# A change to a kernel

A Trainium2 kernel in raw Bass. Each change is traced through the code before it is run; then its result is given, and at the end why.

## The inputs

From the reference program:

~~~python
D_MODEL = 1024
BATCH = 1
SEQ = 256
DEPTH = 2
MIX_WIDTH = D_MODEL
HEAD_DIM = 64
ATTN_WIDTH = D_MODEL // 2
N_Q_HEADS = ATTN_WIDTH // HEAD_DIM
N_KV_HEADS = N_Q_HEADS // 4
KV_WIDTH = N_KV_HEADS * HEAD_DIM
WINDOW = 128
BLOCK = 128
ROPE_THETA = 500000.0
ROPE_DIM = HEAD_DIM // 4
CONV_WIDTH = D_MODEL // 4
CONV_K = 3
POOL_WIDTH = D_MODEL // 4
POOL_WINDOWS = (2, 4, 8, 16)
POOL_GROUP = POOL_WIDTH // len(POOL_WINDOWS)
IN_WIDTH = ATTN_WIDTH + 2 * KV_WIDTH + 3 * CONV_WIDTH + POOL_WIDTH
IN_SPLITS = (ATTN_WIDTH,
             ATTN_WIDTH + KV_WIDTH,
             ATTN_WIDTH + 2 * KV_WIDTH,
             ATTN_WIDTH + 2 * KV_WIDTH + CONV_WIDTH,
             ATTN_WIDTH + 2 * KV_WIDTH + 2 * CONV_WIDTH,
             ATTN_WIDTH + 2 * KV_WIDTH + 3 * CONV_WIDTH)
PEER_HEADS = 8
PEER_NKEYS = 128
PEER_EXPERTS = PEER_NKEYS * PEER_NKEYS
PEER_QDIM = 256
PEER_TOPK = 16
PEER_CHUNK = 128
EPS = 1e-6
MASK_VALUE = -1e30
RMS_EPS = 1e-6
Q_BLOCK = 128
def setup_inputs(seed=0):
    out = dict(first_inputs(seed))
    for name, value in second_inputs(seed + 1).items():
        if name != "x":
            out[name + "_2"] = value
    return out
def setup_inputs(seed=0):
    import zlib
    import numpy as np
    out = dict(_drawn_inputs(seed))
    spreads = {}
    factors = {'norm1_g': 3.192,
     'norm2_g': 20.043,
     'q_norm_g': 8.0,
     'k_norm_g': 8.0,
     'attn_sink': 8.0,
     'mla_q_norm_2': 5.907,
     'mla_kv_norm_2': 2.963,
     'pool_scale': 2.942,
     'rel_bias_2': 3.349,
     'norm_mix_post_2': 6.021,
     'norm_mlp_pre_2': 5.667,
     'norm_mlp_post_2': 6.268,
     'diff_lambda_2': 6.849,
     'diff_subln_2': 8.0}
    for name, (base, spread) in spreads.items():
        noise = np.random.default_rng([zlib.crc32(name.encode()), seed]).standard_normal(out[name].shape)
        drawn = base * np.exp(spread * noise) if base else spread * noise
        out[name] = __import__('jax').numpy.asarray(drawn.astype(out[name].dtype))
    for name, factor in factors.items():
        out[name] = (out[name] * factor).astype(out[name].dtype)
    return out
~~~

## The kernel

This version passes the check below. Parts that the changes do not touch are left out, as marked.

~~~python
from contextlib import ExitStack
import numpy as np
import concourse.bass as bass
from concourse import mybir
F32 = mybir.dt.float32
F32R = mybir.dt.float32r
I32 = mybir.dt.int32
U32 = mybir.dt.uint32
ALU = mybir.AluOpType
ACT = mybir.ActivationFunctionType
X = mybir.AxisListType.X
P = 128
D = 1024
S = 256
T = S // P
KD = D // P
# ... lines 17 to 19 left out
HD = 64
QW, KVW, CW, PW = 512, 128, 256, 256
QKH = (QW + KVW) // HD
PH, PK = 8, 16
NKEYS = 128
# ... lines 25 to 36 stand in the diff
QR, KVR = 256, 128
FF = 4096
NB = 3
# ... lines 40 to 51 left out
class Ring:
    def __init__(self, full, free, uses, per_full=1):
        self.full, self.free, self.per_full = full, free, per_full
        self.at, self.per, self.base, self.nth = {}, {}, {}, {}
# ... lines 56 to 73 left out
    def full_at(self, block, l, name, more=0):
        return self.full[self.buf(block, name)], (self.count(block, l, name) + more) * self.per_full
    def emptied_at(self, block, l, name):
        return self.free[self.buf(block, name)], self.count(block, l, name) + 1
# ... lines 78 to 81 left out
class Signal:
    def __init__(self, sem, a=0, b=0, step=1, primed=0):
        self.sem, self.step, self.primed = sem, step, primed
        self.per = {"a": a, "b": b}
        self.base = {"a": 0, "b": DEPTH * a}
    def at(self, block, l, k):
        return self.sem, (self.base[block] + l * self.per[block] + k) * self.step + self.primed
    def two_before(self, block, l, k):
        return self.sem, self.base[block] + l * self.per[block] + k
class Region:
    def __init__(self, tensor, start=0):
        self.t, self.at = tensor, start
    def take(self, *shape):
        n = int(np.prod(shape))
        v = self.t[:, self.at:self.at + n]
        self.at += n
        if len(shape) == 2:
            v = v.rearrange("p (a b) -> p a b", a=shape[0])
        elif len(shape) == 3:
            v = v.rearrange("p (a b c) -> p a b c", a=shape[0], b=shape[1])
        elif len(shape) == 4:
            v = v.rearrange("p (a b c d) -> p a b c d", a=shape[0], b=shape[1], c=shape[2])
        return v
def spread(ap, axis, n):
    v = ap.unsqueeze(axis)
    shape = list(v.shape)
    shape[axis] = n
    return v.broadcast_to(shape)
# ... lines 110 to 125 left out
TURNS = {
# ... lines 127 to 140 left out
PACK_AT = {}
# ... lines 142 to 161 left out
def two_blocks(nc, io, out):
    ctx = ExitStack()
    with ctx:
        def sem(name):
            return ctx.enter_context(nc.semaphore(name))
        def sb(name, shape, dt=F32):
            return ctx.enter_context(nc.sbuf_tensor(name, shape, dt))
        acc = ctx.enter_context(nc.psum_tensor("acc", [P, 2, 4, S], F32))
        prob_ps = ctx.enter_context(nc.psum_tensor("prob_ps", [P, 2, 512], F32))
        turn_ps = ctx.enter_context(nc.psum_tensor("turn_ps", [P, 2, 512], F32))
        gate_ps = acc[:].rearrange("p b n s -> p b (n s)")
# ... lines 173 to 175 left out
        turns = Ring([sem("turn_full0"), sem("turn_full1")], [sem("turn_free0"), sem("turn_free1")], TURNS)
# ... lines 177 to 181 left out
        gains_in = Signal(sem("gains_in"), a=2, step=16)
        piece_in = [sem(f"piece_in{p}") for p in range(4)]
        bias_row_in = sem("bias_row_in")
        ada_used, ada_sum = sem("ada_used"), sem("ada_sum")
        ada_out, ada_kept = sem("ada_out"), sem("ada_kept")
        htr_hi = Signal(sem("htr_hi"), a=1)
        htr_lo = Signal(sem("htr_lo"), a=1)
# ... lines 189 to 194 left out
        params = Signal(sem("params"), a=12, b=5, step=16)
        post_gains = Signal(sem("post_gains"), b=3, step=16)
        up_weights = Signal(sem("up_weights"), b=4, step=16)
# ... lines 198 to 201 left out
        pre_gain = Signal(sem("pre_gain"), b=1, step=16)
# ... lines 203 to 212 left out
        top_ready = Signal(sem("top_ready"), a=1)
        top_exp = Signal(sem("top_exp"), a=1)
        wq_half, pq_half = Signal(sem("wq_half"), a=4), Signal(sem("pq_half"), a=4)
# ... lines 216 to 223 stand in the diff
        act_rows = Signal(sem("act_rows"), a=S // TOKG)
        gates_full = Signal(sem("gates_full"), a=S // TOKG, primed=2)
        gates_kept = Signal(sem("gates_kept"), a=S // TOKG, primed=2)
# ... lines 227 to 232 left out
        u_in = [Signal(sem(f"u_in{q}"), a=NKEYS // PLACES, step=16) for q in range(PLACES)]
        v_in = [Signal(sem(f"v_in{q}"), a=NKEYS // PLACES, step=16) for q in range(PLACES)]
# ... lines 235 to 256 left out
        passed = {e: sem(f"passed_{e}") for e in ("sp", "pe", "dve", "pool")}
        x = sb("x", [P, T, D])
        ident = sb("ident", [P, P])
        iota = sb("iota", [P, P])
        small = sb("small", [P, 1024])
        with ExitStack() as first:
            arena, slab, hT = (first.enter_context(nc.sbuf_tensor(n, shape, F32)) for n, shape in
                               (("arena", [P, ARENA]), ("slab", [P, 2, 4096]), ("hT", [P, KD, S])))
        with ExitStack() as second:
            def half(name, shape, dt=F32R):
                return second.enter_context(nc.sbuf_tensor(name, shape, dt))
            half("beside_gates", [P, NKEYS * S + D + 2 * S], F32)
            hTr = half("hTr", [P, 2, KD, S])
# ... lines 270 to 275 left out
        sr = Region(small)
# ... lines 277 to 279 left out
        row_at, row_part, col_part = sr.take(PK), sr.take(PK), sr.take(PK)
# ... lines 281 to 289 left out
        conv_w = sr.take(2, 3)
        pool_s = sr.take(2)
        lamc = sr.take(2)
        ldot = sr.take(2)
        lexp = sr.take(2)
        neglam = sr.take(1)
        cT, csg, cac = sr.take(8), sr.take(8), sr.take(8)
# ... lines 297 to 308 stand in the diff
        hn = ra.take(T, D)
        z = ra.take(T, D)
        qT = ra.take(4, S)
# ... lines 312 to 339 left out
        rb = Region(arena, 8192 + 2048)
        scores = rb.take(T, 16, NKEYS)
        pqT = rb.take(2, 4, S)
        top_v = rb.take(T, 2 * PH, PK)
        top_i = rb.take(T, 2 * PH, PK)
        top_f = rb.take(T, 2 * PH, PK)
# ... lines 346 to 367 stand in the diff
        bn = rd.take(T, D)
        wpre, wpost, wmpre, wmpost = rd.take(D), rd.take(D), rd.take(D), rd.take(D)
        subln = rd.take(P)
        cqg, ckvg = rd.take(QR), rd.take(KVR)
        dlam = rd.take(4, HD)
        bias = rd.take(8, T, S)
# ... lines 374 to 399 left out
        with ExitStack() as third:
            def place(name, *shape, dt=F32R):
                return third.enter_context(nc.sbuf_tensor(name, [P, *shape], dt))
# ... lines 403 to 435 left out
        def group(block, g):
            if block == "a":
                return dict(q=lambda hh, t: qT[64 * hh:64 * hh + 64, g, t * P:t * P + P],
                            k=lambda hh: kT[64 * hh:64 * hh + 64, :],
                            v=lambda hh, kt: z[:, kt, 640 + 64 * hh:704 + 64 * hh], dv=64,
                            scale=HD ** -0.5, mask=lambda hh: window)
            if g < 4:
                return dict(q=lambda hh, t: dqT[64 * hh:64 * hh + 64, g, t * P:t * P + P],
                            k=lambda hh: dkT[64 * hh:64 * hh + 64, g, :],
                            v=lambda hh, kt: dv[:, kt, g * P:g * P + P], dv=128,
                            scale=HD ** -0.5, mask=lambda hh: bias[:, g])
            if g < 6:
                h0 = 2 * (g - 4)
                return dict(q=lambda hh, t: mqT[:, h0 + hh, t * P:t * P + P],
                            k=lambda hh: mkT[:, h0 + hh, :],
                            v=lambda hh, kt: mv[:, kt, (h0 + hh) * P:(h0 + hh) * P + P], dv=128,
                            scale=128 ** -0.5, mask=lambda hh: bias[:, DH + h0 + hh])
            h0 = 2 * (g - 6)
            return dict(q=lambda hh, t: qmT[0:LQ, h0 + hh, t * P:t * P + P],
                        k=lambda hh: kmT[0:LQ, h0 + hh, :],
                        v=lambda hh, kt: kv[:, kt, (h0 + hh) * 128 + NOPE:(h0 + hh) * 128 + 128], dv=64,
                        scale=LQ ** -0.5, mask=lambda hh: causal)
# ... lines 458 to 479 left out
        def packed(block, l, name, n=4096, k=None, width=512):
            src = io[f"pack_{block}"][l][:, PACK_AT[block][name]:PACK_AT[block][name] + n]
# ... lines 482 to 485 left out
            src = src.rearrange("p (k n) -> p k n", k=k)
# ... lines 487 to 576 left out
        def mlp_raw(name, where=slab):
            ks = KD if name.startswith("up") else 4
            v = where[:, slabs.buf("b", name), :]
            return lambda h: v[:, 2048 * h:2048 * h + 2048].rearrange("p (k n) -> p k n", k=ks)
        def mlp_source(name, l):
            src = io["pack_b"][l][:, PACK_AT["b"][name]:PACK_AT["b"][name] + 4096]
# ... lines 583 to 604 left out
        def slabs_b(sp, l):
            for i, name in enumerate(SLABS["b"]):
# ... lines 607 to 615 left out
                if name[:2] in ("up", "dn"):
                    s = MLP.index(name)
                    dst, src = slab_at(name, "b"), mlp_source(name, l)
# ... lines 619 to 650 left out
        def _(pe):
# ... lines 652 to 768 left out
            for l in range(DEPTH):
                def ada_added(s, dst):
                    pe.wait_ge(ada_sum, s + 1)
                    pe.matmul(dst, ones, ada_acc[:, s % 2], start=True, stop=True).then_inc(ada_out, 1)
# ... lines 773 to 866 left out
                pe.wait_ge(*accs.emptied_at("a", l, "pool1"))
                gemm_nat("a", l, "out0", lhs=mixT)
                if l == 0:
                    pe.wait_ge(ada_kept, 4)
# ... lines 871 to 874 left out
                wait_turned("a", l, "h2_2", "h2_3", "keys")
# ... lines 876 to 887 left out
                def route(h):
                    c, odd = divmod(h, 2)
                    use = f"s{c}"
                    pe.wait_ge(*(accs.emptied_at("a", l, f"wq{c}") if odd else pq_half.at("a", l, c + 1)))
# ... lines 892 to 895 left out
                    for t in range(T):
                        for f in range(2):
                            ins = pe.matmul(acc[:, accs.buf("a", use), 2 * odd + t, f * P:f * P + P],
                                            pqT[:, c % 2, 2 * odd + f, t * P:t * P + P], keysT[:, f, :],
# ... lines 900 to 902 left out
                for h in range(PH):
                    if h + 1 < PH:
                        queries(h + 1)
# ... lines 906 to 914 stand in the diff
                    pe.wait_ge(t5_skew, 16 * 16)
                    pe.wait_ge(t5_kept, 1)
                    for h in range(8):
                        if h >= 2:
                            pe.wait_ge(t5_done, h - 1)
                        pe.matmul(prob_ps[:, h % 2, :], flip, skewed[:, h].rearrange("p t s -> p (t s)"),
# ... lines 921 to 954 stand in the diff
                def activations(i, m):
                    pe.wait_ge(*ut_act.at("a", l, i + 1))
                    pe.wait_ge(*ut_dve.at("a", l, i + 1))
                    if not (isinstance(i, int) and i < 2):
# ... lines 959 to 977 left out
                pe.wait_ge(*htr_lo.at("a", l, 1))
                if l == 0:
                    pe.wait_ge(ada_kept, 8)
# ... lines 981 to 992 left out
                else:
# ... lines 994 to 996 left out
                    with pe.Fori(0, 12) as it:
                        for j in range(8):
# ... lines 999 to 1001 left out
                            if j == 5:
                                pe.wait_ge(ada_sum, it + (ADA_START + 1))
                                pe.wait_ge(ada_kept, it + (ADA_START - 1))
                                pe.matmul(turn_ps[:, 0], ones, next_sum, start=True, stop=True).then_inc(ada_out, 1)
# ... lines 1006 to 1011 left out
            for l in range(DEPTH):
# ... lines 1013 to 1073 left out
                for i in range(4):
                    turn("b", l, f"qm{i}", [qn[:, t, (2 * i + c) * LQ:(2 * i + c + 1) * LQ] for c in range(2) for t in range(T)],
                         rows=LQ)
                pe.wait_ge(*qk_ready.at("b", l, 4))
                for i in range(4):
                    turn("b", l, f"km{i}", [kf[:, t, (2 * i + c) * LQ:(2 * i + c + 1) * LQ] for c in range(2) for t in range(T)],
                         rows=LQ)
# ... lines 1081 to 1158 left out
        def keep_turned(eng, block, l, use, dst, rows=P, n=512):
            eng.wait_ge(*turns.full_at(block, l, use))
            src = turn_ps[0:rows, turns.buf(block, use), 0:n]
            if len(dst.shape) == 3:
                src = src.rearrange("p (k s) -> p k s", k=dst.shape[1])
            copy(eng, dst, src).then_inc(turns.free_sem(block, use), 1)
        def copy(eng, dst, src):
            return eng.copy(dst, src) if eng is nc.scalar else eng.tensor_copy(dst, src)
        def keep_probs(eng, block, l, g, i):
            use = f"pt{g}_{i}"
            eng.wait_ge(*probs.full_at(block, l, use))
            dst = pT_of(block)[:, g % 2, 2 * i:2 * i + 2].rearrange("p u k s -> p (u k s)")
# ... lines 1171 to 1197 stand in the diff
            eng.drain()
            eng.tensor_tensor(part, part, where, ALU.add)
            eng.drain()
            eng.tensor_scalar(where, part, ROUND_MAGIC, None, ALU.add)
            eng.drain()
            eng.tensor_scalar(pairs[:, 0, :, ks], where, ROUND_MAGIC, None, ALU.subtract)
# ... lines 1204 to 1210 stand in the diff
            def load(sem, dst, src):
                act.dma_start(dst, src).then_inc(sem, 16)
            def wide(row, n):
                return row.unsqueeze(0).broadcast_to([P, n])
            def keep_acc(block, l, use, *pairs):
                act.wait_ge(*accs.full_at(block, l, use))
                for dst, src in pairs[:-1]:
                    act.copy(dst, src)
                act.copy(*pairs[-1]).then_inc(accs.free_sem(block, use), 1)
# ... lines 1220 to 1242 left out
            act.activation(csg, cT, ACT.Exp, scale=-1.0).then_inc(c_exp, 1)
# ... lines 1244 to 1266 left out
            def ada_copied(s, dst, src):
                act.wait_ge(ada_out, s)
                act.copy(dst, src).then_inc(ada_kept, 1)
            for l in range(DEPTH):
                load(params.sem, keys0, io["peer_keys"][l].rearrange("f k d -> k f d"))
# ... lines 1272 to 1303 left out
                for g in range(4):
                    keep_probs(act, "a", l, g, 0)
                    if g + 2 < 4:
                        act.wait_ge(*turns.full_at("a", l, f"pv{g}"))
                        exps("a", l, g + 2)
                if l == 0:
                    for s in (3, 4):
                        ada_copied(s, mod_flat[:, 512 * ADA_ORDER[s]:512 * ADA_ORDER[s] + 512], prob_ps[:, (s - 1) % 2])
                keep_turned(act, "a", l, "mix0", mixT[:, 0:2])
                if l == 0:
                    for s in (5, 6):
                        ada_copied(s, mod_flat[:, 512 * ADA_ORDER[s]:512 * ADA_ORDER[s] + 512], prob_ps[:, (s - 1) % 2])
                for n in range(GC):
                    x_squares((l, f"x{n}"), [(x[:, t, 512 * n:512 * n + 512], sq[:, n, t:t + 1]) for t in range(T)],
# ... lines 1318 to 1323 stand in the diff
                    act.wait_ge(*(accs.full_at("a", l, use) if odd else wq_half.at("a", l, c + 1)))
                    act.copy(pqT[:, c % 2, 2 * odd:2 * odd + 2], whole("a", use)[:, 2 * odd:2 * odd + 2])\
                        .then_inc(accs.free_sem("a", use) if odd else pq_half.sem, 1)
# ... lines 1327 to 1333 left out
                def candidates(h):
                    act.wait_ge(*lists_ready.at("a", l, h + 1))
                    act.copy(top_f[:, :, 2 * h:2 * h + 2], top_i.bitcast(U32)[:, :, 2 * h:2 * h + 2])
                    for t in range(T):
                        first, second = top_v[:, t, 2 * h], top_v[:, t, 2 * h + 1]
                        for i, at, n in ROWS:
                            act.activation(cand[:, t, h, at:at + n], second[:, 0:n], ACT.Identity, bias=first[:, i:i + 1])
                        ins = act.activation(cand[:, t, h, 56:64], first[:, 8:16], ACT.Identity, bias=second[:, 0:1])
                    ins.then_inc(cand_ready.sem, 1)
# ... lines 1343 to 1347 left out
                wq_kept(0)
                for h in range(PH):
                    if h + 1 < PH:
# ... lines 1351 to 1367 stand in the diff
                    load(t5_saved, bias_dram, skewed.rearrange("p h t s -> p (h t s)"))
                else:
                    candidates(PH - 1)
                act.wait_ge(*top_ready.at("a", l, 1))
# ... lines 1372 to 1414 stand in the diff
                        act.wait_ge(*am_full.at("a", l, i - 1))
                    act.copy(utr[:, m % 2, 0], expert_u[:, m % 2]).then_inc(ut_act.sem, 1)
                def gelu(i, m):
                    act.wait_ge(*am_full.at("a", l, i + 1))
                    if not (isinstance(i, int) and i < 2):
                        act.wait_ge(*wt_ready.at("a", l, i - 1))
                    act.activation(ga[:, m % 2, :], prob_ps[:, m % 2, 0:S], ACT.Gelu).then_inc(gelu_done.sem, 1)
                def v_high(i, m, place):
# ... lines 1423 to 1425 left out
                    act.copy(vr[:, 0], expert_v[:, m % 2]).then_inc(v_hi.sem, 1)
                u_high(0, 0, 0)
                act.wait_ge(*htr_lo.at("a", l, 1))
# ... lines 1429 to 1474 left out
            for l in range(DEPTH):
# ... lines 1476 to 1601 left out
                def slab_high(i):
                    act.wait_ge(*slabs.full_at("b", l, MLP[i]))
                    for u in (2 * i, 2 * i + 1):
# ... lines 1605 to 1612 left out
                        act.copy(mlp_high(u), mlp_raw(MLP[i])(u % 2)).then_inc(mlp_hi.sem, 1)
# ... lines 1614 to 1616 left out
                for g in range(4):
                    act.wait_ge(*turns.full_at("b", l, f"hm_{g}"))
                    act.copy(hm_r[0][:, 2 * g:2 * g + 2].rearrange("p k s -> p (k s)"),
                             turn_ps[:, turns.buf("b", f"hm_{g}"), :]).then_inc(hm_hi.sem, 1)
                for i in range(16):
                    if i < 15:
                        slab_high(i + 1)
                    if i < 8:
# ... lines 1625 to 1628 left out
                        act.activation(relu_b[:, i % 2], whole("b", use), ACT.Relu).then_inc(accs.free_sem("b", use), 1)
# ... lines 1630 to 1632 left out
        def _(pool):
            def inverse_roots(block, l, k, n):
                nc.gpsimd.wait_ge(*var_ready.at(block, l, k))
                nc.gpsimd.tensor_tensor(rstd[:, 0:n], var[:, 0:n], neghalf[:, 0:n], ALU.pow).then_inc(rstd_ready.sem, 1)
            nc.gpsimd.memset(pool_lead, 0.0)
            nc.gpsimd.wait_ge(consts_in, 16 * N_CONSTS)
# ... lines 1639 to 1664 stand in the diff
        @block_.vector
        def _(dve_):
            dve = nc.vector
            def mean_squares(rows, scratch, n, at=0):
                for t in range(T):
                    ins = dve.tensor_tensor_reduce(scratch[:, t], rows[:, t], rows[:, t], 1.0 / n, EPS, ALU.mult,
                                                   ALU.add, var[:, at + t:at + t + 1])
# ... lines 1672 to 1708 left out
            def ada_piece(s, p, pieces, total, row):
                dve.wait_ge(piece_in[p], s * 16 + 16)
# ... lines 1711 to 1717 left out
            def ada_first(s):
                for p in range(4):
                    if p == 0:
                        if s >= 3:
                            dve.wait_ge(ada_out, s - 2)
                        dve.wait_ge(bias_row_in, 16 * s)
                    ada_piece(s, p, start_pieces, ada_acc[:, s % 2], bias_row)
                dve.drain().then_inc(ada_sum, 1)
# ... lines 1726 to 1764 left out
            def attended(block, l, g):
# ... lines 1766 to 1768 left out
                src = turn_ps[:, turns.buf(block, use), :].rearrange("p (u e) -> p u e", u=4)[:, :, 0:dvw]
# ... lines 1770 to 1784 left out
                src = src.rearrange("p (hh t) e -> p hh t e", hh=2)
# ... lines 1786 to 1827 left out
            for l in range(DEPTH):
# ... lines 1829 to 1887 left out
                dve.wait_ge(*accs.emptied_at("a", l, "in2"))
# ... lines 1889 to 1912 left out
                for n in range(GC):
                    use, cols = f"out{n}", slice(512 * n, 512 * n + 512)
                    if l == 0 and n == 0:
                        dve.wait_ge(ada_kept, 6)
# ... lines 1917 to 1921 left out
                    dve.tensor_tensor(x[:, :, cols], x[:, :, cols], hn[:, :, cols], ALU.add)
                    x_done()
                    dve.tensor_tensor(hn[:, :, cols], x[:, :, cols], spread(gain2[:, cols], 1, T), ALU.mult)
                variance("a", l, (l, "x1"), True)
                dve.drain()
# ... lines 1927 to 1934 stand in the diff
                    dve.drain()
                    for s, v, i in rows:
                        dve.max_index(i[:, 0:8], v[:, 0:8], s)
                    dve.drain()
                    for s, v, i in rows:
# ... lines 1940 to 1948 left out
                def lists(h):
                    c, odd = divmod(h, 2)
                    dve.wait_ge(*(accs.emptied_at("a", l, f"s{c}") if odd else sk_half.at("a", l, c + 1)))
                    dve.sem_inc(passed["dve"], 1)
                    best16([(scores[:, t, b], top_v[:, t, b], tu[:, t, b]) for t in range(T) for b in (2 * h, 2 * h + 1)])\
                        .then_inc(lists_ready.sem, 1)
                def best_of(h):
# ... lines 1956 to 2005 stand in the diff
                    dve.tensor_tensor(utr[:, m % 2, 1], expert_u[:, m % 2], utr[:, m % 2, 0].bitcast(F32),
                                      ALU.subtract).then_inc(ut_dve.sem, 1)
                def weighted(i, m):
                    dve.wait_ge(*gelu_done.at("a", l, i + 1))
                    row = G[:, i, :] if isinstance(i, int) else G[:, bass.ds(i, 1), :].rearrange("p a s -> p (a s)")
                    g = ga[:, m % 2, :]
# ... lines 2012 to 2034 left out
                else:
# ... lines 2036 to 2039 left out
                    with dve.Fori(0, 12) as it:
                        for j in range(8):
# ... lines 2042 to 2044 left out
                            if j < 4:
                                if j == 0:
                                    dve.wait_ge(ada_out, it + (ADA_START - 1))
                                    dve.wait_ge(bias_row_in, it * 16 + 16 * ADA_START)
                                ada_piece(it + ADA_START, j, next_pieces, next_sum, next_row)
                                if j == 3:
                                    dve.drain().then_inc(ada_sum, 1)
# ... lines 2052 to 2234 left out
def constants():
    tok = np.arange(S)
# ... lines 2237 to 2269 left out
def pack_a(w):
    out = []
    for l in range(DEPTH):
        parts = []
        for name in PACKED["a"]:
            stem, i = name.rstrip("0123456789"), int(name[len(name.rstrip("0123456789")):])
            src = w[{"ada": "w_ada", "in": "w_in", "out": "w_out", "wq": "peer_wq"}[stem]][l]
# ... lines 2277 to 2305 left out
def kernel(**inputs):
# ... lines 2307 to 2316 left out
    for name, a in {**inputs, **constants()}.items():
        a = np.ascontiguousarray(a)
        arrays[f"in_{name}"] = a
        io[name] = nc.dram_tensor(f"in_{name}", a.shape, mybir.dt.from_np(a.dtype), kind="ExternalInput").ap()
# ... lines 2321 to 2324 left out
~~~

## The check

Each version is built for the chip and then run in the instruction-level simulator with its race detector on. The run must end, and the outputs must be finite and agree with the reference within bounds. A version can fail by a data race, a semaphore race, a deadlock, NaN or inf, wrong values, a read of memory that it has not written, or a refusal by the build. The simulator fills memory that was never written with NaN and refuses most reads of bytes that still belong to an earlier tile. The race detector takes semaphore waits and drains, with what follows from them, as order. Queue order serves between TensorE's matmuls and transposes, except in the row-tile case below; on another engine it does not order a compute instruction's write after an earlier compute instruction's read, whatever the distance. It also counts as data races, when nothing orders them, two engines on one PSUM bank and 32-partition quadrant, reads included; two matmuls from different row tiles of one tiling mode into one bank and quadrant; and two Pool instructions in which different Q7 cores both read or both write the same 16 partitions, the cores being counted from each operand's start partition. A wait on an engine's compute instruction covers its earlier compute instructions. Most reads of SBUF or PSUM bytes last written under another tensor's name are refused, padding included.

## Change 1, to the kernel above

~~~diff
--- before.py
+++ after.py
@@ -25,12 +25,11 @@
 PLACES = 2
 HALVES = ((0, 0), (0, 1), (1, 0))
 TOKG = 8
-STEP = 4
 POOLQ = 4
-POOLH = 5
+POOLC = 2
 CANDS = 64
 ROWS = ((0, 0, 16), (1, 16, 8), (2, 24, 8), (3, 32, 8), (4, 40, 4), (5, 44, 4), (6, 48, 4), (7, 52, 4))
-ACTQ = 2
+ACTQ = 3
 DH, MH, LH = 4, 4, 8
 NOPE, ROPE2, VD = 64, 32, 64
 LQ = NOPE + ROPE2
@@ -216,8 +215,8 @@
         s_half, sk_half = Signal(sem("s_half"), a=4), Signal(sem("sk_half"), a=4)
         lists_ready = Signal(sem("lists_ready"), a=PH)
         cand_ready = Signal(sem("cand_ready"), a=PH)
-        places_ready = Signal(sem("places_ready"), a=POOLH)
-        picked = Signal(sem("picked"), a=POOLH)
+        places_ready = Signal(sem("places_ready"), a=POOLC)
+        picked = Signal(sem("picked"), a=POOLC)
         pairs_ready = Signal(sem("pairs_ready"), a=2)
         gated_rows = Signal(sem("gated_rows"), a=S // TOKG)
         plain_rows = Signal(sem("plain_rows"), a=S // TOKG)
@@ -297,12 +296,9 @@
         posi = sr.take(2 * T)
         posf = sr.take(T, 2)
         ang, turnsN, redu, absr = sr.take(48), sr.take(48), sr.take(48), sr.take(48)
-        turn_keys = sr.take(3, STEP * TOKG)
-        second_keys = sr.take(STEP * TOKG)
-        act_keys = sr.take(STEP * TOKG)
         ones = sr.take(P)
         sq = sr.take(2, T)
-        lead, pool_lead = sr.take(T, PK + 1), sr.take(T, PK + 1)
+        lead, pool_lead = sr.take(2 * T, PK + 1), sr.take(2 * T, PK + 1)
         assert sr.at <= 1024
         G = Region(arena).take(NKEYS, S)
         ra = Region(arena)
@@ -346,22 +342,22 @@
         cand = rb.take(T, PH, CANDS)
         best = rb.take(T, PH, PK)
         best_p = rb.take(T, PH * PK)
-        pick, pool_pick = rb.take(T, PK * PK), rb.take(T, PK * PK)
-        pick_t, pool_t = rb.take(4 * T, PK), rb.take(4 * T, PK)
+        pick, pool_pick = rb.take(2 * T * PK, PK), rb.take(2 * T * PK, PK)
+        pick_t, pool_t = rb.take(4 * T, 2 * PK), rb.take(4 * T, 2 * PK)
         pairs = rb.take(3, T, PH * PK)
         assert rb.at <= NKEYS * S, rb.at
         rc = Region(arena, NKEYS * S)
         gate2 = rc.take(D)
         ga = rc.take(2, S)
         cbc = rc.take(KD, P)
-        keys0, keysT = rc.take(2, P), rc.take(2, P)
+        keys0, keysT = (ga[:, i].rearrange("p (f k) -> p f k", f=2) for i in range(2))
         ada_acc = rc.take(2, 512)
         bias_row = rc.take(512)
         rs = Region(slab[:, 1, :])
         rows = rs.take(2, 2, TOKG, P)
         rp = Region(arena, NKEYS * S + D + 2 * S + 2 * KD * S)
         pairsT = rp.take(3, S)
-        key_gap = rp.take(2, P)
+        key_gap = ga.rearrange("p a s -> p (a s)")[:, 0:ACTQ * P].rearrange("p (q k) -> p q k", q=ACTQ)
         assert rs.at <= 4096 and rp.at <= ARENA
         assert rc.at <= NKEYS * S + D + 2 * S + 2 * KD * S, rc.at
         rd = Region(arena)
@@ -906,9 +902,7 @@
                     route(h)
                     if l == 0 and h == 1:
                         pe.wait_ge(ada_kept, 6)
-                        ada_added(7, prob_ps[:, 0])
                         pe.wait_ge(t5_in, 64)
-                        pe.wait_ge(ada_kept, 7)
                         pe.matmul(prob_ps[0:8, 0, :], relb[0:BUCKETS, :], onehot[0:BUCKETS, :], start=True, stop=True)\
                             .then_inc(t5_row, 1)
                 if l == 0:
@@ -921,34 +915,33 @@
                                   start=True, stop=False)
                         pe.matmul(prob_ps[:, h % 2, :], ident[:], causal_a, start=False, stop=True).then_inc(t5_flip, 1)
                     pe.wait_ge(t5_done, 8)
-                    pe.wait_ge(bias_row_in, 16 * 8)
-                    pe.matmul(prob_ps[:, 0], ones, bias_row, start=True, stop=False)
-                    for p in range(4):
-                        pe.wait_ge(piece_in[p], 8 * 16 + 16)
-                        for k in range(2):
-                            ins = pe.matmul(prob_ps[:, 0], cbc[:, 2 * p + k, :], start_pieces[:, p, k],
-                                            start=False, stop=(p == 3 and k == 1))
-                        ins.then_inc(ada_used, 1)
-                    pe.drain().then_inc(ada_out, 1)
-                    pe.sem_inc(ada_sum, 1)
+                    for s in (7, 8):
+                        pe.wait_ge(bias_row_in, 16 * s)
+                        pe.matmul(prob_ps[:, (s - 1) % 2], ones, bias_row, start=True, stop=False)
+                        for p in range(4):
+                            pe.wait_ge(piece_in[p], s * 16 + 16)
+                            for k in range(2):
+                                ins = pe.matmul(prob_ps[:, (s - 1) % 2], cbc[:, 2 * p + k, :], start_pieces[:, p, k],
+                                                start=False, stop=(p == 3 and k == 1))
+                            ins.then_inc(ada_used, 1)
+                        pe.drain().then_inc(ada_out, 1)
+                        pe.sem_inc(ada_sum, 1)
                 pe.wait_ge(*pairs_ready.at("a", l, 1))
-                pe.wait_ge(*picked.at("a", l, POOLH))
+                pe.wait_ge(*picked.at("a", l, POOLC))
                 turn("a", l, "pairs0", [pairs[:, i, t, :] for i in range(2) for t in range(T)])
                 pe.wait_ge(*pairs_ready.at("a", l, 2))
                 turn("a", l, "pairs1", [pairs[:, 2, t, :] for t in range(T)])
                 pe.wait_ge(*accs.emptied_at("a", l, "s2"))
                 pe.wait_ge(*accs.emptied_at("a", l, "s3"))
-                with pe.Fori(0, S // TOKG // STEP) as it:
-                    for j in range(STEP):
-                        n = it * STEP + j
-                        pe.wait_ge(*gated_rows.at("a", l, n + 1))
-                        pe.wait_ge(*plain_rows.at("a", l, n + 1))
-                        pe.wait_ge(*act_rows.at("a", l, n + 1))
-                        pe.wait_ge(*gates_kept.two_before("a", l, n + 1))
-                        for q in range(TOKG):
-                            ins = pe.matmul(gate_ps[:, j % 2, q * P:q * P + P], rows[:, j % 2, 1, q, :], rows[:, j % 2, 0, q, :],
-                                            start=True, stop=True)
-                        ins.then_inc(gates_full.sem, 1)
+                for n in range(S // TOKG):
+                    pe.wait_ge(*gated_rows.at("a", l, n + 1))
+                    pe.wait_ge(*plain_rows.at("a", l, n + 1))
+                    pe.wait_ge(*act_rows.at("a", l, n + 1))
+                    pe.wait_ge(*gates_kept.two_before("a", l, n + 1))
+                    for q in range(TOKG):
+                        ins = pe.matmul(gate_ps[:, n % 2, q * P:q * P + P], rows[:, n % 2, 1, q, :], rows[:, n % 2, 0, q, :],
+                                        start=True, stop=True)
+                    ins.then_inc(gates_full.sem, 1)
                 pe.wait_ge(*gates_kept.at("a", l, S // TOKG))
                 pe.wait_ge(*accs.emptied_at("a", l, "s3"))
                 wait_turned("a", l, "pairs0", "pairs1")
@@ -1171,27 +1164,36 @@
             copy(eng, dst, prob_ps[:, probs.buf(block, use), :]).then_inc(probs.free_sem(block, use), 1)
         def chosen(eng, scratch, at, marks, op, table, dst):
             on_pool = eng is nc.gpsimd
-            p4 = scratch.rearrange("p t (k m) -> p t k m", m=PK)
-            eng.tensor_tensor(p4, spread(at, 3, PK), spread(spread(marks, 1, PK), 1, T), ALU.subtract if on_pool else op)
+            n = 2 * PK
+            for t in range(T):
+                eng.tensor_tensor(scratch[:, t * n:t * n + n], spread(at[:, t], 2, PK), spread(marks, 1, n),
+                                  ALU.subtract if on_pool else op)
             eng.drain()
             if on_pool:
                 eng.tensor_scalar(scratch, scratch, 0.0, None, op)
                 eng.drain()
-            eng.tensor_tensor(p4, p4, spread(table, 2, PK), ALU.mult)
+            for t in range(T):
+                p4 = scratch[:, t * n:t * n + n].rearrange("p (h k) m -> p h k m", h=2)
+                eng.tensor_tensor(p4, p4, spread(table[:, t], 2, PK), ALU.mult)
             eng.drain()
+            p4 = scratch.rearrange("p (t k) m -> p t k m", t=T)
             if on_pool:
                 for w in (8, 4, 2):
-                    eng.tensor_tensor(p4[:, :, :, 0:w], p4[:, :, :, 0:w], p4[:, :, :, w:2 * w], ALU.add)
+                    eng.tensor_tensor(scratch[:, :, 0:w], scratch[:, :, 0:w], scratch[:, :, w:2 * w], ALU.add)
                     eng.drain()
                 return eng.tensor_tensor(dst, p4[:, :, :, 0], p4[:, :, :, 1], ALU.add)
             return eng.tensor_reduce(dst, p4, X, ALU.add)
-        def pick_keys(eng, scratch, tables, led, h):
-            ks = slice(h * PK, h * PK + PK)
+        def pick_keys(eng, scratch, tables, led, c):
+            ks = slice(2 * c * PK, (2 * c + 2) * PK)
             at, part, step, where = (tables[:, i * T:i * T + T] for i in range(4))
+            led = led.rearrange("p (t h) k -> p t h k", t=T)
+            step = step.rearrange("p t (h k) -> p t h k", h=2)
+            keys = top_f.rearrange("p t (h f) k -> p t h f k", f=2)[:, :, 2 * c:2 * c + 2]
             eng.tensor_copy(at, best_p.bitcast(U32)[:, :, ks])
-            eng.tensor_tensor(led[:, :, 1:PK + 1], top_f[:, :, 2 * h], spread(row_part, 1, T), ALU.add)
+            for t in range(T):
+                eng.tensor_tensor(led[:, t, :, 1:PK + 1], keys[:, t, :, 0], spread(row_part, 1, 2), ALU.add)
             eng.drain()
-            eng.tensor_tensor(step, led[:, :, 1:PK + 1], led[:, :, 0:PK], ALU.subtract)
+            eng.tensor_tensor(step, led[:, :, :, 1:PK + 1], led[:, :, :, 0:PK], ALU.subtract)
             eng.tensor_scalar(part, at, -1.0 / CANDS, None, ALU.mult)
             eng.drain()
             chosen(eng, scratch, at, row_at, ALU.is_ge, step, where)
@@ -1204,7 +1206,7 @@
             eng.drain()
             eng.tensor_tensor(part, pairs[:, 0, :, ks], part, ALU.subtract)
             eng.drain()
-            return chosen(eng, scratch, part, col_part, ALU.is_equal, top_f[:, :, 2 * h + 1], pairs[:, 1, :, ks])
+            return chosen(eng, scratch, part, col_part, ALU.is_equal, keys[:, :, :, 1], pairs[:, 1, :, ks])
         @block_.scalar
         def _(act):
             act = nc.scalar
@@ -1318,6 +1320,9 @@
                               sm.rearrange("p a b s -> p (a b s)"))
                 for g in (0, 2):
                     keep_turned(act, "a", l, f"h2_{g}", hT[:, 2 * g:2 * g + 2, :])
+                if l:
+                    act.wait_ge(*turns.emptied_at("a", l, "h2_3"))
+                    act.copy(hTr[:, 0], hT[:]).then_inc(htr_hi.sem, 1)
                 def wq_kept(h):
                     c, odd = divmod(h, 2)
                     use = f"wq{c}"
@@ -1351,17 +1356,16 @@
                         wq_kept(h + 1)
                     s_kept(h)
                     if l == 0 and h == 1:
-                        ada_copied(7, gate2[:, 0:512], prob_ps[:, 0])
                         act.wait_ge(t5_row, 1)
                         act.copy(t5row[0:8, :], prob_ps[0:8, 0, :]).then_inc(t5_kept, 1)
                         act.wait_ge(t5_kept, 1)
                         load(t5_out, t5_dram, t5row[0:8, :])
-                    if h:
+                    if h and h < PH - 1 + l:
                         candidates(h - 1)
                 if l == 0:
                     for h in range(8):
-                        if h == 3:
-                            candidates(PH - 1)
+                        if h in (2, 4):
+                            candidates(PH - 3 + h // 2)
                         act.wait_ge(t5_flip, h + 1)
                         act.copy(skewed[:, h].rearrange("p t s -> p (t s)"), prob_ps[:, h % 2, :]).then_inc(t5_done, 1)
                     act.wait_ge(t5_done, 8)
@@ -1372,43 +1376,32 @@
                 b2 = pairs[:, 2].rearrange("p t k -> p (t k)")
                 act.activation(b2, b2, ACT.Exp).then_inc(top_exp.sem, 1)
                 if l == 0:
-                    ada_copied(8, gate2[:, 512:1024], prob_ps[:, 0])
-                act.copy(hTr[:, 0], hT[:]).then_inc(htr_hi.sem, 1)
+                    for s in (7, 8):
+                        ada_copied(s, gate2[:, 512 * (s - 7):512 * (s - 7) + 512], prob_ps[:, (s - 1) % 2])
+                    act.copy(hTr[:, 0], hT[:]).then_inc(htr_hi.sem, 1)
                 keep_turned(act, "a", l, "pairs0", pairsT[:, 0:2])
                 act.wait_ge(*turns.emptied_at("a", l, "pairs1"))
                 if l == 0:
                     act.wait_ge(t5_saved, 16)
-                def one_hot(j, keys, at):
+                def one_hot(n):
+                    act.wait_ge(*gates_full.two_before("a", l, n + 1))
+                    at = n * TOKG + POOLQ
                     for q in range(ACTQ):
-                        act.activation(key_gap[:, q], iota[:], ACT.Square, bias=keys[:, at + q:at + q + 1], scale=-1.0)
+                        act.activation(key_gap[:, q], iota[:], ACT.Square, bias=pairsT[:, 1, at + q:at + q + 1], scale=-1.0)
                     act.drain()
-                    for q in range(ACTQ):
-                        ins = act.activation(rows[:, j % 2, 1, POOLQ + q, :], key_gap[:, q], ACT.Relu, bias=1.0, scale=-1.0)
-                    ins.then_inc(act_rows.sem, 1)
+                    act.activation(rows[:, n % 2, 1, POOLQ:POOLQ + ACTQ, :], key_gap, ACT.Relu, bias=1.0, scale=-1.0)\
+                        .then_inc(act_rows.sem, 1)
                     act.drain()
-                def gates_out(n, j):
+                def gates_out(n):
                     act.wait_ge(*gates_full.at("a", l, n + 1))
-                    src = gate_ps[:, j % 2, :].rearrange("p (q e) -> p e q", q=TOKG)
-                    at = bass.ds(n * TOKG, TOKG) if not isinstance(n, int) else slice(n * TOKG, n * TOKG + TOKG)
-                    act.copy(G[:, :, at], src).then_inc(gates_kept.sem, 1)
-                def group_step(n, j, more=True):
-                    if more:
-                        act.wait_ge(*gates_full.two_before("a", l, n + 2))
-                        one_hot(j + 1, act_keys, j * TOKG + POOLQ)
-                    gates_out(n, j)
+                    src = gate_ps[:, n % 2, :].rearrange("p (q e) -> p e q", q=TOKG)
+                    act.copy(G[:, :, n * TOKG:n * TOKG + TOKG], src).then_inc(gates_kept.sem, 1)
                 act.wait_ge(*turns.emptied_at("a", l, "pairs0"))
-                act.wait_ge(*gates_full.two_before("a", l, 1))
-                one_hot(0, pairsT[:, 1], POOLQ)
-                last = S // TOKG // STEP - 1
-                with act.Fori(0, last) as it:
-                    act.copy(act_keys, pairsT[:, 1, bass.ds(it * (STEP * TOKG) + TOKG, STEP * TOKG)])
-                    act.drain()
-                    for j in range(STEP):
-                        group_step(it * STEP + j, j)
-                act.copy(act_keys[:, 0:(STEP - 1) * TOKG], pairsT[:, 1, last * STEP * TOKG + TOKG:S])
-                act.drain()
-                for j in range(STEP):
-                    group_step(last * STEP + j, j, more=j < STEP - 1)
+                one_hot(0)
+                for n in range(S // TOKG):
+                    if n + 1 < S // TOKG:
+                        one_hot(n + 1)
+                    gates_out(n)
                 def u_high(i, m, place):
                     act.wait_ge(*u_in[m % 2].at("a", l, place + 1))
                     if not (isinstance(i, int) and i < 2):
@@ -1639,26 +1632,21 @@
             for l in range(DEPTH):
                 for k, n in enumerate((T, T * QKH, T)):
                     inverse_roots("a", l, k + 1, n)
-                for h in range(POOLH):
-                    nc.gpsimd.wait_ge(*places_ready.at("a", l, h + 1))
+                for c in range(POOLC):
+                    nc.gpsimd.wait_ge(*places_ready.at("a", l, c + 1))
                     nc.gpsimd.sem_inc(passed["pool"], 1)
-                    pick_keys(nc.gpsimd, pool_pick, pool_t, pool_lead, h).then_inc(picked.sem, 1)
+                    pick_keys(nc.gpsimd, pool_pick, pool_t, pool_lead, c).then_inc(picked.sem, 1)
                     nc.gpsimd.drain()
                 nc.gpsimd.wait_ge(*turns.emptied_at("a", l, "pairs0"))
                 nc.gpsimd.sem_inc(passed["pool"], 1)
-                with nc.gpsimd.Fori(0, S // TOKG // STEP) as it:
-                    nc.gpsimd.tensor_copy(second_keys, pairsT[:, 1, bass.ds(it * (STEP * TOKG), STEP * TOKG)])
-                    nc.gpsimd.drain()
-                    for j in range(STEP):
-                        n = it * STEP + j
-                        nc.gpsimd.wait_ge(*gates_full.two_before("a", l, n + 1))
-                        nc.gpsimd.sem_inc(passed["pool"], 1)
-                        for q in range(POOLQ):
-                            tok = j * TOKG + q
-                            ins = nc.gpsimd.tensor_scalar(rows[:, j % 2, 1, q, :], iota[:], second_keys[:, tok:tok + 1],
-                                                          None, ALU.is_equal)
-                        ins.then_inc(plain_rows.sem, 1)
-                    nc.gpsimd.drain()
+                for n in range(S // TOKG):
+                    nc.gpsimd.wait_ge(*gates_full.two_before("a", l, n + 1))
+                    nc.gpsimd.sem_inc(passed["pool"], 1)
+                    for q in range(POOLQ):
+                        tok = n * TOKG + q
+                        ins = nc.gpsimd.tensor_scalar(rows[:, n % 2, 1, q, :], iota[:], pairsT[:, 1, tok:tok + 1],
+                                                      None, ALU.is_equal)
+                    ins.then_inc(plain_rows.sem, 1)
             for l in range(DEPTH):
                 for k, n in enumerate((T, 2 * T, T * DH, T, T, T)):
                     inverse_roots("b", l, k + 1, n)
@@ -1927,8 +1915,9 @@
                 modulated("a", l, 3, mod[:, 3])
                 for g in (1, 3):
                     keep_turned(dve, "a", l, f"h2_{g}", hT[:, 2 * g:2 * g + 2, :])
-                if l == 0:
-                    ada_first(7)
+                if l:
+                    dve.wait_ge(*htr_hi.at("a", l, 1))
+                    dve.tensor_tensor(hTr[:, 1], hT[:], hTr[:, 0].bitcast(F32), ALU.subtract).then_inc(htr_lo.sem, 1)
                 def best16(rows):
                     for s, v, i in rows:
                         dve.max(v[:, 0:8], s)
@@ -1956,50 +1945,45 @@
                     dve.wait_ge(*cand_ready.at("a", l, h + 1))
                     dve.sem_inc(passed["dve"], 1)
                     ins = best16([(cand[:, t, h], best[:, t, h], bu[:, t, h * PK:(h + 1) * PK]) for t in range(T)])
-                    if h < POOLH:
+                    if h % 2 and h < 2 * POOLC:
                         ins.then_inc(places_ready.sem, 1)
                 lists(0)
                 for h in range(1, PH):
                     lists(h)
                     best_of(h - 1)
-                    if h > POOLH:
-                        dve.drain()
-                        pick_keys(dve, pick, pick_t, lead, h - 1)
+                dve.drain()
+                pick_keys(dve, pick, pick_t, lead, 2)
                 best_of(PH - 1)
                 dve.drain()
                 bflat = best.rearrange("p t h k -> p (t h) k")
                 gflat = pairs[:, 2].rearrange("p t (h k) -> p (t h) k", k=PK)
                 dve.tensor_tensor(gflat, bflat, bflat[:, :, 0:1].broadcast_to([P, T * PH, PK]), ALU.subtract)\
                     .then_inc(top_ready.sem, 1)
-                pick_keys(dve, pick, pick_t, lead, PH - 1).then_inc(pairs_ready.sem, 1)
+                pick_keys(dve, pick, pick_t, lead, 3).then_inc(pairs_ready.sem, 1)
                 dve.wait_ge(*top_exp.at("a", l, 1))
                 dve.tensor_reduce(dsum, gflat, X, ALU.add)
                 dve.drain()
                 dve.reciprocal(dsum, dsum)
                 dve.drain()
                 dve.tensor_tensor(gflat, gflat, spread(dsum, 2, PK), ALU.mult).then_inc(pairs_ready.sem, 1)
-                dve.wait_ge(*htr_hi.at("a", l, 1))
-                dve.tensor_tensor(hTr[:, 1], hT[:], hTr[:, 0].bitcast(F32), ALU.subtract).then_inc(htr_lo.sem, 1)
                 keep_turned(dve, "a", l, "pairs1", pairsT[:, 2], n=S)
+                if l == 0:
+                    dve.wait_ge(*htr_hi.at("a", l, 1))
+                    dve.tensor_tensor(hTr[:, 1], hT[:], hTr[:, 0].bitcast(F32), ALU.subtract).then_inc(htr_lo.sem, 1)
                 dve.wait_ge(*turns.emptied_at("a", l, "pairs0"))
                 dve.sem_inc(passed["dve"], 1)
                 dve.drain()
-                with dve.Fori(0, S // TOKG // STEP) as it:
-                    dve.tensor_copy(turn_keys, pairsT[:, :, bass.ds(it * (STEP * TOKG), STEP * TOKG)])
-                    dve.drain()
-                    for j in range(STEP):
-                        n = it * STEP + j
-                        dve.wait_ge(*gates_full.two_before("a", l, n + 1))
-                        for q in range(TOKG):
-                            tok = j * TOKG + q
-                            dve.tensor_scalar(rows[:, j % 2, 0, q, :], iota[:], turn_keys[:, 0, tok:tok + 1],
-                                              turn_keys[:, 2, tok:tok + 1], ALU.is_equal, ALU.mult)
-                        for q in range(POOLQ + ACTQ, TOKG):
-                            tok = j * TOKG + q
-                            ins = dve.tensor_scalar(rows[:, j % 2, 1, q, :], iota[:], turn_keys[:, 1, tok:tok + 1], None,
-                                                    ALU.is_equal)
-                        ins.then_inc(gated_rows.sem, 1)
-                    dve.drain()
+                for n in range(S // TOKG):
+                    dve.wait_ge(*gates_full.two_before("a", l, n + 1))
+                    for q in range(TOKG):
+                        tok = n * TOKG + q
+                        dve.tensor_scalar(rows[:, n % 2, 0, q, :], iota[:], pairsT[:, 0, tok:tok + 1],
+                                          pairsT[:, 2, tok:tok + 1], ALU.is_equal, ALU.mult)
+                    for q in range(POOLQ + ACTQ, TOKG):
+                        tok = n * TOKG + q
+                        ins = dve.tensor_scalar(rows[:, n % 2, 1, q, :], iota[:], pairsT[:, 1, tok:tok + 1], None,
+                                                ALU.is_equal)
+                    ins.then_inc(gated_rows.sem, 1)
                 dve.wait_ge(*gates_kept.at("a", l, S // TOKG))
                 def u_low(i, m):
                     dve.wait_ge(*ut_act.at("a", l, i + 1))
~~~

### Trace

1. Hunks in order.
 - Constants: STEP and POOLH go, POOLC = 2 arrives, ACTQ 2 to 3.
 - `places_ready`, `picked`: counts per layer 5 to 2.
 - `small`: three key copies removed; `lead`, `pool_lead` doubled to [4, 17].
 - Arena: `pick`, `pool_pick` become [64, 16]; `pick_t`, `pool_t` [8, 32]; `keys0`, `keysT`, `key_gap` become views of `ga`.
 - PE: modulation piece 7 moves from DVE plus PE to PE after the t5 work; gate loop unrolled.
 - `chosen`, `pick_keys`: two heads per call.
 - ACT: for l = 1 the `hTr[:, 0]` copy moves up beside the `h2` copies; candidates 6 and 7 move into the t5 loop for l = 0; one-hot takes 3 tokens.
 - Pool: two pair calls, unrolled loop.
 - DVE: `ada_first(7)` gone; low `hTr` half early for l = 1; pair calls 2 and 3; unrolled loop.

2. Space. `sr`: minus 96, 32 and 32, plus 68, so smaller. `rb` starts at 10240: scores 4096 gives 14336, pqT 16384, three top arrays 17920, cand 18944, best and best_p 19456, the picks 2048 give 21504, the tables 512 give 22016, pairs 768 give 22784, under 32768. Whether `skewed` lies in 21504..22784 is in left-out lines.

3. Shapes in `pick_keys`. `led` [P,2,2,17]; `led[:, t, :, 1:17]` is [P,2,16], matching `keys[:, t, :, 0]` and `spread(row_part, 1, 2)`. `step` is [P,2,2,16]. In `chosen`, n = 32: `at[:, t]` spread gives [P,32,16], marks [P,32,16]. `table[:, t]` spread on axis 2 gives [P,2,16,16], as p4. The reduction of [P,2,32,16] gives [P,2,32], which fits `where` and `pairs[:, 1, :, ks]` with ks 32 wide. Three free dimensions at most. The Pool tree adds widths 8, 4, 2 with drains, then 0 + 1. The drains between phases cover each reuse of scratch.

4. Who fills which head? Pool c = 0, 1 covers heads 0..3, released by `if h % 2 and h < 2 * POOLC`, at h = 1 and 3: two increments for POOLC = 2. DVE calls 2 and 3 cover 4..7. Call 2 follows best_of(6) and a drain; call 3 follows best_of(7) and a drain. PE waits picked 2 and pairs_ready 1. Counts agree.

5. Candidates, l = 0: `h < PH - 1 + l` gives h = 1..6, heads 0..5; then t5 h = 2 gives 6, and h = 4 gives 7. l = 1: heads 0..6, then the else branch gives 7. Could it lock? candidates(7) needs lists(7), which DVE issues before best_of(6), and best_of(6) needs only candidates(6). No cycle there.

6. Modulation 7 and 8. After `t5_done` 8 both prob banks are read out. s = 7 writes bank 0, s = 8 bank 1; ACT waits `ada_out` 7 and 8 and copies from the same banks. `ada_used` rises four per s and `ada_sum` one, as with `ada_first`. The later PE use waits `ada_kept` 8. Piece 7 is now consumed only after every `route`; whether SP queues a wq load behind the loading of piece 8 is in left-out lines, so a stall there cannot be judged.

7. `ga` views. `keys0` is `ga[:, 0]`, 256 floats as [2,128]; `keysT` the other half; `key_gap` 384 floats. One-hot comes after the keys were used for scores, and the Relu is followed by `act.drain()` before the next Square or a Gelu. The load of `keys0` for l = 1 heads ACT's layer and overwrites `ga[:, 0]`, which DVE's weighted(126) of l = 0 reads. gelu(127) waits `wt_ready` 126, covering weighted(0..125) only. The end of ACT's layer is left out, so this one stays open.

8. Rows. Pool tokens 0..3, ACT 4..6, DVE `range(7, 8)` token 7: eight. n = 0 uses slot 0, n = 1 slot 1, n = 31 slot 1; each producer waits `gates_full.two_before(n + 1)`, and primed = 2 lets the first two through. ACT: one_hot(0), then one_hot(n + 1) ahead of gates_out(n); 32 increments. DVE's `pairsT[:, 2]` was written by itself, with `dve.drain()` before the loop. ACT's `pairsT[:, 1]` was written by its own copy, and `act.wait_ge(*turns.emptied_at("a", l, "pairs0"))` waits on that copy's increment. This closes.

9. The moved `hTr` copy at l = 1. ACT issues:
 `for g in (0, 2): keep_turned(act, "a", l, f"h2_{g}", hT[:, 2 * g:2 * g + 2, :])`
 then `act.wait_ge(*turns.emptied_at("a", l, "h2_3"))`
 then `act.copy(hTr[:, 0], hT[:]).then_inc(htr_hi.sem, 1)`.
 The last instruction reads all eight slices of hT. Slices 2, 3, 6, 7 are DVE's from g = 1 and 3. Slices 0, 1, 4, 5 are ACT's own. Is each write awaited?

10. DVE's: the wait names the free semaphore of h2_3's buffer, which DVE increments on its h2_3 copy; that covers h2_1, earlier on the same engine. Closed.

11. ACT's g = 2 write of `hT[:, 4:6]`: its increment goes to `turns.free_sem("a", "h2_2")`. The ring has two semaphores, and the split (0, 2) to ACT against (1, 3) to DVE fits alternating buffers, so h2_2 and h2_3 are on different semaphores; the table itself is left out. Does h2_3 imply h2_2 some other way? PE's turn h2_3 reuses the buffer of h2_1 and needs that one emptied, not h2_2. DVE's h2_3 copy waits only the full signal. Thus nothing printed orders the end of ACT's h2_2 copy before the read.

12. Does ACT's queue order it? The next engine instruction after the write is the reader; the wait between them is handled by the sequencer. The Trainium skill's Vector page measures a reader right behind a writer on the same engine getting a stale tail, reports a ScalarE accumulator read stale as the next scale, and asks for a semaphore. The check counts waits and drains as order, with queue order only for TensorE. No drain stands here. At l = 0 the copy comes after the later `top_ready` wait and others, far downstream. At l = 1 the write and the read of `hT[:, 4:6]` on ACT are unordered.

13. DVE's low half at l = 1 waits `htr_hi`, which follows DVE's own h2_3 through ACT's wait. That side is ordered and adds no fault. `cbc`, `ada_acc` and `bias_row` under `hTr` are finished with by `ada_out` 8 in layer 0.

14. Weighing: the ACT read-after-write on `hT[:, 4:6]` at l = 1 has no ordering line on any schedule. The `ga` reload and SP's load order are only possible faults. The forecast is a data race reported between ACT's h2_2 copy and its `hTr[:, 0]` copy in the second layer, with doubt left for the unseen buffer table and layer end.

Verdict before the run: it fails with a data race (chance of passing: 27 in 100).

### Result

The version failed with a data race.

~~~text
RaceCondition: Single-core race (core 0)
READ(hT) without proper synchronization with prior op WRITE(hT) which is Activation instruction #880, but this READ is only synchronized with Activation instructions through #879.
Prior Instruction I-10582 : ACT TensorCopy wait:S[turn_full0]>=19 out=[dt.float32@hT_set+1024:[[2048, 128], [1, 512]]] in=[dt.float32@turn_ps_set:[[1024, 128], [1, 512]]]  update:S[turn_free0]++1
Current Instruction I-10584 : ACT TensorCopy wait:S[turn_free1]>=20 out=[dt.float32r@hTr_set:[[4096, 128], [1, 2048]]] in=[dt.float32@hT_set:[[2048, 128], [1, 2048]]]  update:S[htr_hi]++1
~~~

## Trying a fix

Steps 10 to 12 found this fault. The prior instruction I-10582, Activation #880 with turn_free0, is ACT's h2_2 copy; hT_set+1024 is slice 4. The current one, I-10584, waits on turn_free1 only. The copy needs ACT's own writes completed; a drain supplies that.

~~~diff
--- before.py
+++ after.py
@@ -1323,4 +1323,5 @@
                 if l:
                     act.wait_ge(*turns.emptied_at("a", l, "h2_3"))
+                    act.drain()
                     act.copy(hTr[:, 0], hT[:]).then_inc(htr_hi.sem, 1)
                 def wq_kept(h):
~~~

The drain completes both ACT writes of hT before the wide copy reads it, while the kept wait covers DVE's slices. It adds no semaphore count and no space, and everything ACT drains is already released by PE's turns, so no lock arises. DVE's low half follows through htr_hi. What remains is a hidden fault later in the second layer, such as an overlay of ga; layer 0 has already run the same gate code. Chance of passing: 86 in 100.

The patched version passed the check.

The run confirms that `act.drain()` ahead of the wide copy removes the race and that no other fault shows in the check; the patched version was not run on a chip. The patch cures the fault. It gives up only an overlap of the `hTr[:, 0]` copy with the tail of ACT's own earlier work, and keeps the early copy at l = 1. A wait on `turns.emptied_at("a", l, "h2_2")` would be another place to mend.

## Why change 1 failed

The deciding rule is the check's: it takes waits and drains as order, and queue order only between TensorE instructions.

Before the change the copy stood after `act.wait_ge(*top_ready.at("a", l, 1))`. PE's `wait_turned("a", l, "h2_2", "h2_3", "keys")` precedes `route`, whose results lead through the lists and `top_ready` back to ACT.

For a chip: the Vector page measured stale same-engine reads on VectorE and for a ScalarE accumulator used as the next scale, not for this pair. Here the reader reaches column 1024 only after 1024 others, so actual harm is unclear.

The trace in hindsight. Steps 11 and 12 decided it. One detail of step 1 is wrong, without effect: `candidates(PH - 1)` already stood in the t5 loop at `h == 3`, so only head 6 moves into it and head 7 goes from 3 to 4.

Step 11 inferred the alternating buffers, their table being left out; the message confirms them. It left slices 0 and 1 unclosed; "synchronized with Activation instructions through #879" shows that everything before the `h2_2` copy was covered.

The `ga` reload of step 7 and the load order of step 6 rested on left-out lines. The patched version has the same code there and passed, so the check found neither; that settles nothing about a chip.

To carry over. When a copy is moved up beside the instructions that fill its source, list every writer of the source, the copying engine itself included, and match each to a wait or drain. Here the wait on the other buffer's semaphore did not cover the copying engine's own last write.
